# A change to a kernel

A Trainium2 kernel in Tile. Each change is traced through the code before it is run; then its result is given, and at the end why.

## The inputs

From the reference program:

~~~python
D_MODEL = 1024
BATCH = 1
SEQ = 256
DEPTH = 2
MLA_HEADS = 6
MLA_NOPE = 64
MLA_ROPE = 32
MLA_V = 64
MLA_Q_RANK = 256
MLA_KV_RANK = 128
ATTN_Q_BLOCK = 128
RET_HEADS = 5
RET_DK = 64
RET_DV = 64
RET_CHUNK = 128
MOBA_HEADS = 5
MOBA_DH = 64
MOBA_BLOCK = 256
MOBA_TOPK = 3
MOBA_Q_CHUNK = 64
ROPE_THETA = 10000.0
LN_EPS = 1e-5
RMS_EPS = 1e-6
D_FF = 2816
N_EXPERTS = 8
TOP_K = 2
D_FF_EXPERT = 3584
DN_ALPHA = (2 * DEPTH) ** 0.25
DN_BETA = (8 * DEPTH) ** -0.25
W_MLA_OUT = MLA_HEADS * MLA_V
W_RET_OUT = RET_HEADS * RET_DV
W_MOBA_OUT = MOBA_HEADS * MOBA_DH
MIX_WIDTH = W_MLA_OUT + W_RET_OUT + W_MOBA_OUT
IN_SIZES = (MLA_Q_RANK, MLA_KV_RANK, MLA_ROPE,
            RET_HEADS * RET_DK, RET_HEADS * RET_DK, RET_HEADS * RET_DV, RET_HEADS * RET_DV,
            MOBA_HEADS * MOBA_DH, MOBA_HEADS * MOBA_DH, MOBA_HEADS * MOBA_DH)
D_IN = sum(IN_SIZES)
N_DENSE = (DEPTH + 1) // 2
N_MOE = DEPTH // 2
kernel_name = "hymba_mla_retnet_moba_deepnorm_moe"
~~~

The reference program's inputs, by name, type and shape:

~~~text
x: float32 [1, 256, 1024]
ln_emb_g: float32 [1024]
ln_emb_b: float32 [1024]
w_in: float32 [2, 1024, 2656]
q_norm_g: float32 [2, 256]
kv_norm_g: float32 [2, 128]
w_uq: float32 [2, 256, 576]
w_ukv: float32 [2, 128, 768]
beta_mla: float32 [2, 384]
beta_moba: float32 [2, 320]
w_o: float32 [2, 1024, 1024]
ln1_g: float32 [2, 1024]
ln1_b: float32 [2, 1024]
ffn_w_gate: float32 [1, 1024, 2816]
ffn_w_up: float32 [1, 1024, 2816]
ffn_w_down: float32 [1, 2816, 1024]
router: float32 [1, 1024, 8]
exp_w_gate: float32 [1, 8, 1024, 3584]
exp_w_up: float32 [1, 8, 1024, 3584]
exp_w_down: float32 [1, 8, 3584, 1024]
ln2_g: float32 [2, 1024]
ln2_b: float32 [2, 1024]
~~~

## The kernel

This version passes the check below. Parts that the changes do not touch are left out, as marked.

~~~python
import math
from contextlib import ExitStack
import numpy as np
import concourse.bass as bass
import concourse.tile as tile
from concourse import mybir
from concourse._compat import with_exitstack
F32 = mybir.dt.float32
F32R = mybir.dt.float32r
BF16 = mybir.dt.bfloat16
AF = mybir.ActivationFunctionType
ALU = mybir.AluOpType
AX = mybir.AxisListType
PS = bass.MemoryType.PSUM
P = 128
D = 1024
S = 256
KD = D // P
DEPTH = 2
HA, HB, HC = 6, 5, 5
NOPE, ROPE, DV = 64, 32, 64
D_FF = 2816
NE = 8
FE = 3584
ALPHA = (2 * DEPTH) ** 0.25
LN_EPS = 1e-5
RMS_EPS = 1e-6
NEG = -1.0e30
SPL = 5
WR = (0, 0, 0, 0, 4)
EARLY = 12
WT = (3, 4)
START = (False, True, False, True)
R1, R2 = (0, 1), (0, 5)
WF = 6
HBUF = 3
NEXT = (True, False, True, False)
R3 = (0, 7)
WS = (8,3)
FENT = ((0, None, 2), (1, None, SPL))
ORDER = (0, 0, 0, 0, 1, 1, 1, 1, 1, 0, 0, 2)
LAST = (7, 6)
POOL_LO = ()
SILU_N, MULT_N, HT_N, FOLD_N = 4, 4, 4, 2
W_A = 416
W_R = 320
GU_CH = D_FF // 256
FM = FE // 512
IN_A = 0
IN_QK = IN_A + 8 * W_A
IN_QK4 = IN_QK + 8 * 512
IN_MV = IN_QK4 + 8 * 128
IN_RQ = IN_MV + 8 * W_R
IN_RK = IN_RQ + 8 * W_R
IN_RV = IN_RK + 8 * W_R
IN_RG = IN_RV + 8 * W_R
IN_ALL = IN_RG + 8 * W_R
C_MA = 0
C_AL = C_MA + 256
C_DE = C_AL + HC * 256
C_CS = C_DE + HB * 256
C_CB = C_CS + 256
C_SB = C_CB + 2 * 64
C_ALL = C_SB + 2 * 64
M_ID = 0
M_IO = M_ID + 128
M_E8 = M_IO + 128
M_UT = M_E8 + 8
M_ON = M_UT + 128
M_ALL = M_ON + 128
V_Q = 0
V_KV = V_Q + 2 * 2
V_BE = V_KV + 2
V_CA = V_BE + 2 * 8
V_SA = V_CA + 2 * 32
V_ALL = V_SA + 2 * 32
@with_exitstack
def trunk(ctx: ExitStack, tc: tile.TileContext, x, consts, mconsts, vecs, lnrows, w_in, w_uq, w_ukv, w_o,
          ffn_gu, ffn_dn, router, e_gate, e_up, e_down, out):
    nc = tc.nc
    cpool = ctx.enter_context(tc.tile_pool(name="cpool", bufs=1))
    raws = ctx.enter_context(tc.tile_pool(name="raws", bufs=ORDER.count(0)))
    spl = ctx.enter_context(tc.tile_pool(name="spl", bufs=SPL))
    small = ctx.enter_context(tc.tile_pool(name="small", bufs=3))
    acc = ctx.enter_context(tc.tile_pool(name="acc", bufs=4, space=PS))
    wps = ctx.enter_context(tc.tile_pool(name="wps", bufs=4, space=PS))
    def bank(pool, name):
        return pool.tile([P, 512], F32, tag="acc" if pool is acc else "wps", name=name)
    mc = cpool.tile([P, M_UT], F32, name="mc")
    vec = cpool.tile([P, V_ALL], F32, name="vec")
    mhalf = cpool.tile([P, 8], F32, name="mhalf")
    nc.vector.memset(mhalf, -0.5)
    ident = mc[:, M_ID:M_ID + 128]
    utb = cpool.tile([P, P], BF16, name="utb")
    onb = cpool.tile([P, P], BF16, name="onb")
    def load(t, src, eng=None):
        (eng or nc.sync).dma_start(t, src)
        return t
    def chunk(src, n, cut=2048, pools=(raws, raws), parts=1):
        segs = []
        def fetch(pool, tag, a, b, w, **kw):
            t = pool.tile([P, w], F32, tag=tag, name="raw", **kw)
            c = (b - a) // parts
            from_, o = (src, a) if len(src.shape) == 2 else (src[a // 2048], a % 2048)
            for i in range(parts):
                nc.sync.dma_start(t[:, i * c:(i + 1) * c], from_[:, o + i * c:o + (i + 1) * c])
            segs.append((a, b, t))
# ... lines 108 to 112 left out
        def cols(o, w):
            for a, b, t in segs:
                if a <= o < b:
                    return t[:, o - a:o - a + w]
# ... lines 117 to 119 left out
    def after(*ins):
        st = ExitStack()
        for i in ins:
            st.enter_context(tc.issue_after(i.ins))
        return st
    def split(src, n, lo_eng=None):
        hi = spl.tile([P, 1024], F32R, tag="whi", name="whi")
        lo = spl.tile([P, 1024], F32R, tag="wlo", name="wlo")
        ins, eng = plan.pop(0) if plan else ((), lo_eng)
        with after(*ins):
            last[0] = nc.scalar.copy(hi[:, :n], src)
            last[1] = (eng or nc.vector).tensor_tensor(lo[:, :n], src, hi.bitcast(F32)[:, :n], ALU.subtract)
        return hi, lo
    def hold_splits(*steps):
        plan.clear()
        for ins, eng, n in steps:
            plan.extend([(ins, eng)] * n)
    def mm3(o, ahi, alo, bhi, blo, start, stop):
        nc.tensor.matmul(o, ahi, bhi, start=start, stop=False)
        nc.tensor.matmul(o, ahi, blo, start=False, stop=False)
        return nc.tensor.matmul(o, alo, bhi, start=False, stop=stop)
    def transpose(o, src):
        nc.tensor.transpose(o, src, ident)
    def rpow(o, src, n):
        nc.gpsimd.tensor_tensor(o, src, mhalf[:, :n], ALU.pow)
    def ln_half(r, n, s):
        if n == 0:
            nc.gpsimd.tensor_scalar(s[:, 2:3], s[:, 0:1], -1.0 / 512, None, ALU.mult)
        jk = wps.tile([P, 512], F32, tag="wps", name="jk")
        nc.scalar.activation(jk, r[:, n * 512:(n + 1) * 512], AF.Square, bias=s[:, 2:3], accum_out=s[:, 3 + n:4 + n])
    def ln_sum(r, src, ps, s, scale=ALPHA, halves=(0, 1)):
        for n in halves:
            cs = slice(n * 512, (n + 1) * 512)
            nc.vector.scalar_tensor_tensor(r[:, cs], src[:, cs], scale, ps[n], ALU.mult, ALU.add, accum_out=s[:, n:n + 1])
            ln_half(r, n, s)
    def ln_stats(s):
        nc.vector.tensor_scalar(s[:, 5:6], s[:, 0:1], s[:, 1:2], -1.0 / D, ALU.add, ALU.mult)
        nc.vector.tensor_scalar(s[:, 6:7], s[:, 1:2], s[:, 0:1], 1.0 / D, ALU.subtract, ALU.mult)
        nc.gpsimd.tensor_tensor(s[:, 6:7], s[:, 6:7], s[:, 6:7], ALU.mult)
        nc.gpsimd.tensor_scalar(s[:, 7:8], s[:, 3:4], 1.0 / D, LN_EPS, ALU.mult, ALU.add)
        nc.gpsimd.tensor_tensor(s[:, 7:8], s[:, 7:8], s[:, 6:7], ALU.subtract)
# ... lines 161 to 173 left out
    def keep_warm(b, rhs, n, lhs=ident):
        for i in range(n):
            nc.tensor.matmul(b[:, 0:256], lhs, rhs[:, 0:256], start=True, stop=True)
    def to_T(src, rhs=None, n=0):
        pts = [bank(wps, "pt") for _ in range(2)]
        keep_warm(pts[0], rhs, n)
        for q, pt in enumerate(pts):
            for j in range(4):
                transpose(pt[:, j * P:(j + 1) * P], src[:, (4 * q + j) * P:(4 * q + j + 1) * P])
        return pts
    def split_T(pts, tt, xhi, xlo, *wait):
        t_ = slice(tt * P, (tt + 1) * P)
        with after(*wait):
            for q in range(2):
                ks = slice(4 * q, 4 * q + 4)
                pv_ = pts[q].rearrange("p (a b) -> p a b", b=P)
                i1 = nc.scalar.copy(xhi[:, ks, t_], pv_)
                i2 = nc.vector.tensor_tensor(xlo[:, ks, t_], pv_, xhi.bitcast(F32)[:, ks, t_], ALU.subtract)
        return i1, i2
    def mixer(l, pool, poolb, cst, xhi, xlo, xres, raw, rest):
        qs = [slice(tt * P, (tt + 1) * P) for tt in range(2)]
        def kx(k, tt):
            return xhi[:, k, qs[tt]], xlo[:, k, qs[tt]]
        def proj_tok(off, n, post, kq=2, tt_outer=False, raw=None, rest=None):
            raw = chunk(w_in[l, :, off:off + 8 * n], 8 * n, 4 * n if kq < 3 else 6 * n) if raw is None else raw
            bs = [bank(acc, "pj") for _ in range(2)]
            sp = {}
            def one(k, tt):
                if k % kq == 0 and k not in sp:
                    m = min(kq, 8 - k)
                    sp[k] = split(raw(k * n, m * n), m * n)
                hi, lo = sp[k - k % kq]
                c = slice((k % kq) * n, (k % kq + 1) * n)
                return mm3(bs[tt][:, :n], *kx(k, tt), hi[:, c], lo[:, c], k == 0, k == 7)
# ... lines 208 to 234 left out
        cn = pool.tile([P, 2, 416], F32, tag="cn", name="cn")
        kp = pool.tile([P, 2, 128], F32, tag="kp", name="kp")
        nc.gpsimd.memset(kp, 0.0)
        def post_A(tt, ps):
            ss = small.tile([P, 2], F32, tag="ss", name="ss")
            jk = pool.tile([P, D], BF16, tag="oa", name="jk")
            nc.scalar.activation(jk[:, 0:256], ps[:, 0:256], AF.Square, accum_out=ss[:, 0:1])
            nc.scalar.activation(jk[:, 256:384], ps[:, 256:384], AF.Square, accum_out=ss[:, 1:2])
            ms = small.tile([P, 2], F32, tag="ms", name="ms")
            nc.vector.tensor_scalar(ms[:, 0:1], ss[:, 0:1], 1.0 / 256, RMS_EPS, ALU.mult, ALU.add)
            nc.vector.tensor_scalar(ms[:, 1:2], ss[:, 1:2], 1.0 / 128, RMS_EPS, ALU.mult, ALU.add)
            rs = small.tile([P, 2], F32, tag="rs2", name="rs2")
# ... lines 247 to 251 left out
            t1 = small.tile([P, 32], F32, tag="kr1", name="kr1", bufs=1)
            t2 = small.tile([P, 32], F32, tag="kr2", name="kr2", bufs=1)
# ... lines 254 to 259 left out
        mqk = pool.tile([P, 5, 256], F32, tag="mqk", name="mqk")
        mk4 = pool.tile([64, 256], F32, tag="mk4", name="mk4")
        def post_QK(bs):
            for i, b in enumerate(bs):
                o = mqk[:, 2 * i:2 * i + 2, :].rearrange("p a b -> p (a b)")
                if i % 2:
                    nc.vector.tensor_copy(o, b)
                else:
                    nc.scalar.copy(o, b)
        def post_QK4(bs):
            nc.vector.tensor_copy(mqk[0:64, 4, :], bs[0][0:64, 0:256])
            nc.scalar.copy(mk4, bs[0][64:128, 0:256])
        proj_feat(IN_QK, 4, 2, post_QK)
        if l == 0:
            load(cst, consts)
            load(mc[:, M_IO:], mconsts[:, M_IO:M_UT])
            uo = load(pool.tile([P, 2, P], F32, tag="oa", name="uo"), mconsts[:, M_UT:])
# ... lines 277 to 279 left out
        mv = pool.tile([P, 2, W_R], F32, tag="mv_", name="mv_")
# ... lines 281 to 283 left out
        cT = [pool.tile([P, 3, 256], F32R, tag="cqT" + x, name="cT") for x in "hl"]
        def scaled_T(k, b, g):
            nc.scalar.activation(cT[0][:, k, :], b, AF.Copy, scale=g)
            nc.vector.scalar_tensor_tensor(cT[1][:, k, :], b, g, cT[0].bitcast(F32)[:, k, :], ALU.mult, ALU.subtract)
# ... lines 288 to 299 left out
        kT = poolb.tile([P, HA, 256], F32, tag="kT", name="kT")
        nc.scalar.copy(kT[64:128, :, :], b2[64:128, 256:512].unsqueeze(1).to_broadcast([64, HA, 256]))
        qT = poolb.tile([P, HA, 256], F32, tag="qT", name="qT")
# ... lines 303 to 318 left out
        va = pool.tile([P, 2, 384], F32, tag="va", name="va")
# ... lines 320 to 324 left out
        def pv(b, pT, vt, h):
            hs = slice(h * 64, (h + 1) * 64)
            nc.tensor.matmul(b[:, 384:448], pT[:, 0:P], vt[:, 0, hs], start=True, stop=False)
            nc.tensor.matmul(b[:, 448:512], pT[:, P:2 * P], vt[:, 0, hs], start=False, stop=False)
            nc.tensor.matmul(b[:, 448:512], pT[:, 2 * P:3 * P], vt[:, 1, hs], start=False, stop=True)
            return b[:, 384:512].rearrange("p (a b) -> p a b", b=64)
        exps = []
        def softmax_head(h, qT_, kT_, vt, tab, scale, og):
# ... lines 333 to 335 left out
            sm = pool.tile([P, 384], F32, tag="sm", name="sm", bufs=HBUF)
            pr = pool.tile([P, 384], F32, tag="pr", name="pr", bufs=HBUF)
            mx = small.tile([P, 2], F32, tag="mx", name="mx")
            nb = small.tile([P, 2], F32, tag="nb", name="nb")
            su = small.tile([P, 2], F32, tag="su", name="su")
            ri = small.tile([P, 2], F32, tag="ri", name="ri")
# ... lines 342 to 353 left out
            pT = pool.tile([P, 384], F32, tag="pTs", name="pTs", bufs=HBUF)
# ... lines 355 to 360 left out
        mix = [cpool.tile([P, D], F32, tag="r", name="mix", bufs=2) for _ in range(2)]
        def rms_group(og, W, moff):
            for tt in range(2):
                ov = og[:, tt].rearrange("p h d -> p (h d)")
                ss = small.tile([P, 1], F32, tag="ssg", name="ssg")
                jk = pool.tile([P, 384], F32, tag="sm", name="jk", bufs=HBUF)
                nc.scalar.activation(jk[:, :W], ov, AF.Square, accum_out=ss)
                ms = small.tile([P, 1], F32, tag="msg", name="msg")
                nc.vector.tensor_scalar(ms, ss, 1.0 / W, RMS_EPS, ALU.mult, ALU.add)
                rs = small.tile([P, 1], F32, tag="rsg", name="rsg")
                rpow(rs, ms, 1)
                nc.vector.tensor_scalar_mul(mix[tt][:, moff:moff + W], ov, rs)
        def pair(t, base_q, last):
            def f(h):
                if h == 4:
                    return last
                r = slice((h % 2) * 64, (h % 2) * 64 + 64)
                return t[r, base_q + h // 2, :]
            return f
        mq_f = pair(mqk, 0, mqk[0:64, 4, :])
        mk_f = pair(mqk, 2, mk4)
        rqk = pool.tile([P, 2, 640], F32, tag="uq", name="rqk")
        def rope(tt, ps, off):
# ... lines 384 to 386 left out
            t12 = pool.tile([P, 2, 5, 64], F32, tag="cn", name="rt", bufs=1)
# ... lines 388 to 397 left out
        oc = pool.tile([P, 2, HC, 64], F32, tag="oc", name="oc")
# ... lines 399 to 401 left out
        oa = pool.tile([P, 2, HA, 64], F32, tag="oa", name="oa")
# ... lines 403 to 405 left out
        rT = pool.tile([P, 5, 256], F32, tag="mqk", name="rT")
        rk4 = pool.tile([64, 256], F32, tag="mk4", name="rk4")
# ... lines 408 to 420 left out
        rv = pool.tile([P, 2, W_R], F32, tag="mv_", name="rv")
        proj_tok(IN_RV, W_R, lambda tt, ps: nc.scalar.copy(rv[:, tt, :], ps[:, :W_R]), kq=3)
        rg = pool.tile([P, 2, W_R], F32, tag="cqTh", name="rg")
        def gate(tt, ps):
            with after(exps[-1]):
                nc.scalar.activation(rg[:, tt, :], ps[:, :W_R], AF.Silu)
        proj_tok(IN_RG, W_R, gate, kq=3)
        ob_ = pool.tile([P, 2, HB, 64], F32, tag="oc", name="ob_")
        gmv = pool.tile([P, 2, HB, 2], F32, tag="gmv", name="gmv")
        for h in range(HB):
# ... lines 431 to 433 left out
            pT = pool.tile([P, 384], F32, tag="pTs", name="pTs", bufs=HBUF)
# ... lines 435 to 438 left out
            for tt in range(2):
                st = small.tile([P, 6], F32, tag="gst", name="gst", bufs=2)
                nc.vector.bn_stats(st, ob_[:, tt, h, :])
                nc.vector.bn_aggr(gmv[:, tt, h, :], st)
        for tt in range(2):
            ve = small.tile([P, 5], F32, tag="gve", name="gve")
            nc.vector.tensor_scalar_add(ve, gmv[:, tt, :, 1], RMS_EPS)
            rs = small.tile([P, 5], F32, tag="grs", name="grs")
# ... lines 447 to 452 left out
    def mixer_out(l, pool, mix, xres):
        qs = [slice(tt * P, (tt + 1) * P) for tt in range(2)]
        mhi = pool.tile([P, KD, S], F32R, tag="qT", name="mhi")
        mlo = pool.tile([P, KD, S], F32R, tag="kT", name="mlo")
        def turn(ks, tt, *wait):
            with after(*wait):
                pt = bank(wps, "mt")
                for j, k in enumerate(ks):
                    transpose(pt[:, j * P:(j + 1) * P], mix[tt][:, k * P:(k + 1) * P])
                for j, k in enumerate(ks):
                    be = vec[:, V_BE + 8 * l + k:V_BE + 8 * l + k + 1]
                    hv = mhi[:, k, qs[tt]]
                    nc.scalar.activation(hv, pt[:, j * P:(j + 1) * P], AF.Copy, scale=be)
                    nc.vector.scalar_tensor_tensor(mlo[:, k, qs[tt]], pt[:, j * P:(j + 1) * P], be,
                                                   hv.bitcast(F32), ALU.mult, ALU.subtract)
        for ks in ((0, 1, 2), (3, 4)):
# ... lines 469 to 471 left out
        raw = [chunk(w_o[l, :, 4096 * c:4096 * (c + 1)], 4096) for c in range(2)]
        i = None
        for ks in ((0,), (1,), (2,), (3,), (4,), (5, 6, 7)):
# ... lines 475 to 483 left out
    def residual(ob, xres):
        o = []
        for tt in range(2):
            r = cpool.tile([P, D], F32, tag="r", name="r", bufs=2)
            sums = small.tile([P, 10], F32, tag="sums", name="sums")
            ln_sum(r, xres[tt], ob[tt], sums)
            o.append((r, sums))
        return o
    def ffn(pool, xhi, xlo, xres, nxt):
        hts = [[None, None] for _ in range(2)]
        def hh_t(x, j):
            if hts[x][j // 11] is None:
                hts[x][j // 11] = pool.tile([P, 11, S], F32R, tag="h%s%d" % (("hi", "lo")[x], j // 11), name="ht")
            return hts[x][j // 11][:, j % 11, :]
        ob = [[bank(acc, "fo") for _ in range(2)] for _ in range(2)]
        def gu(c):
# ... lines 500 to 512 left out
            for j in range(2):
                sg = pool.tile([P, 256], F32, tag="sg", name="sg", bufs=2)
                nc.scalar.activation(sg, bs[j][:, 0:256], AF.Silu)
                hh = pool.tile([P, 256], F32, tag="hh", name="hh", bufs=2)
# ... lines 517 to 519 left out
        draw = {}
        def down(js, then=None):
            sp = {}
            for j in js:
                c = j // 4
                if c not in draw:
                    nj = min(4, 22 - 4 * c)
                    draw[c] = chunk(ffn_dn[:, 4096 * c:4096 * c + 1024 * nj], 1024 * nj)
                sp[j] = split(draw[c](j % 4 * D, D), D)
            for tt in range(2):
                t_ = slice(tt * P, (tt + 1) * P)
                for n in range(2):
                    for j in js:
                        cs = slice(n * 512, n * 512 + 512)
                        mm3(ob[tt][n], hh_t(0, j)[:, t_], hh_t(1, j)[:, t_], sp[j][0][:, cs], sp[j][1][:, cs], j == 0, j == 21)
                    if then:
                        then(tt, n)
# ... lines 537 to 543 left out
        def then(tt, n):
            if n == 0:
                r = cpool.tile([P, D], F32, tag="r", name="r", bufs=2)
                sums = small.tile([P, 10], F32, tag="sums", name="sums")
                o.append((r, sums))
            if (tt, n) == (1, 0):
                nxt.turn()
            ln_sum(o[tt][0], xres[tt], ob[tt], o[tt][1], halves=(n,))
            if (tt, n) == (0, 1):
                nxt.norm(o[0])
        down([18, 19, 20, 21], then)
        return o
    def moe(pool, raws2, raws3, r, gb, rw):
# ... lines 557 to 559 left out
        def mchunk(src, parts=1):
            pools = []
            for _ in range(2):
                i = nchunk[0]
                nchunk[0] += 1
                pools.append((pool, "xg") if i == EARLY else (raws, raws2, raws3)[ORDER[(i - (i > EARLY)) % 12]])
            return chunk(src, 4096, pools=pools, parts=parts)
        def sm8(name, n=NE, dt=F32):
            return pool.tile([P, 2, n], dt, tag=name, name=name)
        def hh_t():
            return pool.tile([P, 512], F32, tag="hh", name="hh", bufs=2)
# ... lines 571 to 573 left out
        lint = pool.tile([P, NE], mybir.dt.int32, tag="lint", name="lint")
        posds = []
        fold = pool.tile([P, P], F32R, tag="fold", name="fold")
# ... lines 577 to 582 left out
        for tt in range(2):
# ... lines 584 to 596 left out
            lts = pool.tile([NE, P], F32, tag=("pm", "pTm")[tt], name="lts")
# ... lines 598 to 600 left out
            lg = pool.tile([P, NE], F32, tag="lg", name="lg", bufs=2)
# ... lines 602 to 607 left out
        for tt in range(2):
            lg = lgs[tt]
            def top(src, v, nm):
                nc.vector.tensor_reduce(v[:, tt], src, AX.X, ALU.max)
                eq = pool.tile([P, NE], F32, tag=nm + "e", name="eq", bufs=2)
                nc.vector.scalar_tensor_tensor(eq, src, v[:, tt], e8, ALU.is_equal, ALU.mult)
                m = pool.tile([P, 1], F32, tag=nm + "m", name="m", bufs=2)
                nc.vector.tensor_reduce(m, eq, AX.X, ALU.max)
                return eq, m
            eq, m = top(lg, v0, "a")
            nc.vector.tensor_scalar(s0[:, tt], eq, m, None, ALU.is_equal)
            l2 = pool.tile([P, NE], F32, tag="l2", name="l2", bufs=2)
# ... lines 620 to 634 left out
        def gather(pr):
            pm = pool.tile([P, 2, 256], F32R, tag="pm", name="pm")
# ... lines 637 to 642 left out
            xgs = [pool.tile([P, KD, P, 2], F32R, tag="xg", name="xg", bufs=3) for j in range(2)]
            def part(k2):
                for hl, src in enumerate((xth, xtl)):
                    b = bank(acc, "gx")
                    for kk in range(2):
                        k = 2 * k2 + kk
                        for tt in range(2):
                            nc.tensor.matmul(b[:, kk * 256:(kk + 1) * 256], src[:, tt, k * P:(k + 1) * P], pm[:, tt, :],
                                             start=(kk == 0 and tt == 0), stop=(kk == 1 and tt == 1))
                    bv = b.rearrange("p (a b) -> p a b", b=256)
                    for j in range(2):
                        o = xgs[j][:, 2 * k2:2 * k2 + 2, :, hl]
                        if j == 0:
                            nc.vector.tensor_copy(o, bv[:, :, 0:P])
                        else:
                            nc.scalar.copy(o, bv[:, :, P:256])
            return pm, xgs, part
        def counts():
            cmax = pool.tile([P, 1], F32, tag="cmax", name="cmax")
            nc.vector.tensor_reduce(cmax, pc[:, 16:24], AX.X, ALU.max)
            cint = pool.tile([P, 1], mybir.dt.int32, tag="cint", name="cint")
            nc.vector.tensor_copy(cint, cmax)
            return cint
        def weights():
            dv, ex, w0, w1, gt = sm8("dv", 1), sm8("ex", 1), sm8("w0", 1), sm8("w1", 1), sm8("gt")
            nc.vector.tensor_tensor(dv, v1, v0, ALU.subtract)
            nc.scalar.activation(ex, dv, AF.Exp)
            nc.vector.tensor_scalar_add(w0, ex, 1.0)
            nc.vector.reciprocal(w0, w0)
            nc.vector.tensor_tensor(w1, ex, w0, ALU.mult)
            nc.vector.tensor_tensor(gates, s0, w0.to_broadcast([P, 2, NE]), ALU.mult)
            nc.vector.tensor_tensor(gt, s1, w1.to_broadcast([P, 2, NE]), ALU.mult)
            nc.vector.tensor_tensor(gates, gates, gt, ALU.add)
            lf, posd = sm8("s1"), sm8("gt")
            for tt in range(2):
                nc.vector.tensor_scalar(lf[:, tt], pc[:, 16:24], 64.5, 64.0, ALU.is_le, ALU.mult)
                nc.vector.memset(lf[:, tt, 0:1], 0.0)
            nc.vector.tensor_copy(lint, lf[:, 0])
            nc.vector.tensor_tensor(posd, posm, lf, ALU.add)
            posds.append(posd)
        def gather2(pr, pm, xgs):
            gs = pool.tile([P, 2], F32, tag="gs", name="gs")
            pT = pool.tile([P, 2, 2, P], F32R, tag="pTm", name="pTm")
            for j in range(2):
                for tt in range(2):
                    nc.vector.tensor_scalar(pm[:, tt, j * P + 64:(j + 1) * P], iota[:, 64:P],
                                            posds[0][:, tt, 2 * pr + j:2 * pr + j + 1], None, ALU.is_equal)
            pmf = pm.bitcast(F32)
            for j in range(2):
                b = bank(acc, "gsb")
                for tt in range(2):
                    nc.tensor.matmul(b[:, 256:264], pmf[:, tt, j * P:(j + 1) * P], gates[:, tt, :], start=(tt == 0), stop=False)
                for tt in range(2):
                    nc.tensor.matmul(b[:, tt * P:(tt + 1) * P], pmf[:, tt, j * P:(j + 1) * P], ident, start=False, stop=(tt == 1))
                nc.vector.tensor_copy(gs[:, j:j + 1], b[:, 256 + 2 * pr + j:257 + 2 * pr + j])
                nc.scalar.copy(pT[:, j, :, :], b[:, 0:256].rearrange("p (a b) -> p a b", b=P))
            return [(gs[:, j:j + 1], pT[:, j]) for j in range(2)]
        nsplit = [0]
        later = []
        def defer(n, fn):
            later.append([n, fn])
        def msplit(src):
            i_ = nsplit[0]
            nsplit[0] += 1
            pool_lo = i_ % 12 in POOL_LO
            t = split(src, 1024, nc.gpsimd if pool_lo else nc.vector)
            if not pool_lo:
                dve[0] = last[1]
            for q in list(later):
                q[0] -= 1
                if q[0] == 0:
                    later.remove(q)
                    q[1]()
            return t
        dve = [None]
        few = [None] * NE
        def load_few(e):
            few[e] = nc.tensor.value_load(lint[0:1, e:e + 1], min_val=0, max_val=64)
        def either(e, heavy, light):
            if few[e] is None:
                return heavy()
            with tc.If(few[e] == 0) as cmp:
                heavy()
            with cmp.Else():
                light()
        def folded(e, b, fl):
            if few[e] is not None:
                with tc.If(few[e] != 0):
                    nc.tensor.matmul(b, fold, fl[0], start=False, stop=True, skip_group_check=True)
        def gate_up(e, m, xg, part=None, mid=None):
            hh = hh_t()
            bs = [bank(wps, "eg") for _ in range(2)]
            dyn = few[e] is not None
            if part:
                part(0)
            def copy_for_fold(g, fl):
                with after(last[0]):
                    fl.append(pool.tile([P, 512], F32R, tag="fl", name="fl"))
                    nc.scalar.copy(fl[0], bs[g])
            fls = [[], []]
            for g, w in enumerate((e_gate, e_up)):
                raw = mchunk(w[e, m], 2 if g == 1 and (e, m) == LAST else 1)
                for q in range(2):
                    if part and g == 0:
                        sp = []
                        for k in range(4 * q, 4 * q + 4):
                            if k % 2 == 0:
                                if k < 6:
                                    part(k // 2 + 1)
                                sp.append(msplit(raw(k * 512, 1024)))
                            cs = slice((k % 2) * 512, (k % 2 + 1) * 512)
                            mm3(bs[g], xg[:, k, :, 0], xg[:, k, :, 1], sp[-1][0][:, cs], sp[-1][1][:, cs], k == 0, k == 7)
                        continue
                    sp = [msplit(raw(k * 512, 1024)) for k in (4 * q, 4 * q + 2)]
                    parts_ = [(k, sp[k // 2 % 2][0][:, k % 2 * 512:k % 2 * 512 + 512],
                               sp[k // 2 % 2][1][:, k % 2 * 512:k % 2 * 512 + 512]) for k in range(4 * q, 4 * q + 4)]
                    def heavy():
                        for k, hi, lo in parts_:
                            mm3(bs[g], xg[:, k, :, 0], xg[:, k, :, 1], hi, lo, k == 0, k == 7)
                    def light():
                        for k, hi, lo in parts_:
                            x2 = xg[:, k, 0:64, :].rearrange("p a b -> p (a b)")
                            nc.tensor.matmul(bs[g], x2, hi, start=(k == 0), stop=False)
                            nc.tensor.matmul(bs[g], x2, lo, start=False, stop=(k == 7))
                    either(e, heavy, light)
                    if g == 1 and q == 0:
                        folded(e, bs[0], fls[0])
                if dyn:
                    if g == 0 or (e, m) != LAST:
                        defer(FOLD_N, lambda g=g: copy_for_fold(g, fls[g]))
                    else:
                        copy_for_fold(g, fls[g])
                if g == 0:
                    if mid:
                        mid()
                    def silu():
                        with after(last[0]):
                            nc.scalar.activation(hh, bs[0], AF.Silu)
                    defer(SILU_N, silu)
            def mult():
                with after(dve[0]):
                    nc.vector.tensor_tensor(hh, bs[1], hh, ALU.mult)
            def fold_up():
                folded(e, bs[1], fls[1])
                if (e, m) == LAST:
                    mult()
            if e == 0 and m == 0:
                mult()
            elif (e, m) != LAST:
                defer(MULT_N, mult)
            return hh, fold_up
        def turn(hh, n, o=0):
            b = bank(acc, "ht")
            for j in range(4):
                transpose(b[:, j * P:(j + 1) * P], hh[:, j * P:(j + 1) * P])
            ht = wk[:, o:o + 1024].rearrange("p (a b c) -> p a b c", b=2, c=P)
            def halves():
                bv = b.rearrange("p (a b) -> p a b", b=P)
                with after(last[0]):
                    nc.scalar.copy(ht[:, :, 0], bv)
                with after(dve[0]):
                    nc.vector.tensor_tensor(ht[:, :, 1], bv, ht[:, :, 0].bitcast(F32), ALU.subtract)
            if n:
                defer(n, halves)
            else:
                halves()
            return ht
        def down(e, m, ht, yb, fold_up=None, hook=None):
            raw = mchunk(e_down[e, m], 2 if e == NE - 1 and m >= FM - 2 else 1)
            for q in range(2):
                sp = [msplit(raw(j * D, D)) for j in (2 * q, 2 * q + 1)]
                def heavy():
                    for j in (2 * q, 2 * q + 1):
                        hi, lo = sp[j % 2]
                        for n in range(2):
                            cs = slice(n * 512, n * 512 + 512)
                            mm3(yb[n], ht[:, j, 0], ht[:, j, 1], hi[:, cs], lo[:, cs], m == 0 and j == 0, m == FM - 1 and j == 3)
                def light():
                    for j in (2 * q, 2 * q + 1):
                        h2 = ht[:, j].rearrange("p a b -> p (a b)")[:, 0:256:2]
                        for n in range(2):
                            for i in range(2):
                                nc.tensor.matmul(yb[n], h2, sp[j % 2][i][:, n * 512:n * 512 + 512],
                                                 start=(m == 0 and j == 0 and i == 0), stop=(m == FM - 1 and j == 3 and i == 1))
                either(e, heavy, light)
                if q == 0 and fold_up:
                    fold_up()
            if hook:
                hook()
        def scaled(yb, gs, swap):
            ys_ = []
            for n in range(2):
                o = 1024 * (n if swap else 1 - n)
                yh, yl = [wk[:, o + 512 * i:o + 512 + 512 * i] for i in range(2)]
                nc.scalar.activation(yh, yb[n], AF.Copy, scale=gs)
                nc.vector.scalar_tensor_tensor(yl, yb[n], gs, yh.bitcast(F32), ALU.mult, ALU.subtract)
                ys_.append((yh, yl))
            return ys_
        def scatter(e, ys_, pT):
            for n in range(2):
                for tt in range(2):
                    b = bank(acc, "sc")
                    nc.tensor.matmul(b, pT[:, tt, :], ys_[n][0], start=True, stop=False)
                    nc.tensor.matmul(b, pT[:, tt, :], ys_[n][1], start=False, stop=True)
                    if e == NE - 1:
                        ln_sum(ya[tt], ya[tt], {n: b}, fsums[tt], 1.0, (n,))
                    else:
                        cs = slice(n * 512, (n + 1) * 512)
                        nc.vector.tensor_tensor(ya[tt][:, cs], ya[tt][:, cs], b, ALU.add)
        def ln_rows_bc2():
            o = pool.tile([P, 2, D], F32, tag="xg", name="gb", bufs=3)
            rows = pool.tile([1, 2, D], F32, tag="xg", name="row", bufs=3)
            for n in range(2):
                load(rows[:, n], lnrows[8 + n:9 + n, :])
                nc.gpsimd.partition_broadcast(o[:, n], rows[:, n])
            return [o[:, n] for n in range(2)]
        def overflow():
            cnt = nc.values_load(cint[0:1, 0:1], min_val=0, max_val=S)
            with tc.If(cnt > P):
                wf = raws3.tile([P, 2048], F32, tag="raw", name="wf")
                with tc.For_i(0, NE) as e:
                    pc2 = pool.tile([P, 2, 1], F32, tag="pc2", name="pc2")
                    nc.vector.tensor_copy(pc2, posm[:, :, bass.ds(e, 1)])
                    gc2 = pool.tile([P, 2, 1], F32, tag="gc2", name="gc2")
                    nc.vector.tensor_copy(gc2, gates[:, :, bass.ds(e, 1)])
                    nc.vector.tensor_scalar_add(pc2, pc2, -float(P))
                    pmT = pool.tile([P, 2, 2, P], F32, tag="pm", name="pm2")
# ... lines 870 to 872 left out
                    gs = pool.tile([P, 2], F32, tag="gs2", name="gs2")
# ... lines 874 to 893 left out
                    for m in range(FM):
# ... lines 895 to 910 left out
                        for j in range(4):
                            for n in range(2):
                                nc.tensor.matmul(y2[n], ht[:, j, :], raw(j * D + n * 512, 512),
                                                 start=(m == 0 and j == 0), stop=(m == FM - 1 and j == 3))
                    for n in range(2):
                        yf = wf[:, 512:1024]
                        nc.vector.tensor_scalar_mul(yf, y2[n], gs[:, 0:1])
                        for tt in range(2):
                            b = bank(wps, "sc2")
                            nc.tensor.matmul(b, pT[:, tt, :], yf, start=True, stop=True)
                            cs = slice(n * 512, (n + 1) * 512)
                            nc.vector.tensor_tensor(ya[tt][:, cs], ya[tt][:, cs], b, ALU.add)
                for tt in range(2):
                    for n in range(2):
                        nc.vector.tensor_reduce(fsums[tt][:, n:n + 1], ya[tt][:, n * 512:(n + 1) * 512], AX.X, ALU.add)
                        ln_half(ya[tt], n, fsums[tt])
        post = prev = None
        sc = {}
        half = {0: gather(0)}
        fsums = [small.tile([P, 10], F32, tag="sums", name="sums") for _ in range(2)]
        yb = {}
        ht = [None]
        def finish(e, m, ht, fold_up=None, hook=None):
            nonlocal post
            if m == 0:
                yb[e] = [bank(acc, "y") for _ in range(2)]
            down(e, m, ht, yb[e], fold_up, hook)
            if m == FM - 1:
                gs, pT = sc[e // 2][e % 2]
                ys_ = scaled(yb[e], gs, e == NE - 1)
                post = lambda: scatter(e, ys_, pT)
        for e in range(NE):
            pr = e // 2
            for m in range(FM):
                def mid():
                    nonlocal post
                    if post is not None:
                        post()
                        post = None
                    if m == 1 and e % 2 == 0:
                        sc[pr] = gather2(pr, *half[pr][:2])
                    if prev is not None:
                        ht[0] = turn(prev[2], HT_N)
                hh, fold_up = gate_up(e, m, half[pr][1][e % 2], half[0][2] if e == 0 and m == 0 else None, mid)
                if e == 0 and m == 0:
                    cint = counts()
                    weights()
                    for tt in range(2):
                        nc.scalar.activation(ya[tt], ya[tt], AF.Copy, scale=ALPHA)
                if prev is not None:
                    h2 = [ht[0]]
                    finish(*prev[:2], ht[0], fold_up, (lambda: h2.append(turn(hh, 0, 1024))) if (e, m) == LAST else None)
                if m == 3 and e == NE - 1:
                    gb = ln_rows_bc2()
                if m == 3 and e < NE - 1:
                    load_few(e + 1)
                if m == 3 and e % 2 == 1 and e < NE - 1:
                    half[pr + 1] = gather(pr + 1)
                    for k2 in range(4):
                        half[pr + 1][2](k2)
                prev = (e, m, hh)
        finish(*prev[:2], h2[1])
        post()
        overflow()
# ... lines 975 to 980 left out
    x3p = ctx.enter_context(tc.tile_pool(name="x3p", bufs=3))
    def x3(dt, name, shape=(P, KD, S)):
        return x3p.tile(list(shape), dt, tag="x3", name=name)
    def gb_load(i):
        t = x3(F32, "gb", (P, 2, D))
        return [load(t[:, n, :], lnrows[2 * i + n:2 * i + n + 1, :].partition_broadcast(P)) for n in range(2)]
    with tc.tile_pool(name="pre", bufs=1, reuse_waits="tile") as pre:
        cst = pre.tile([P, C_ALL], F32, name="cst")
        gb = None
        r = None
        def win_a(l):
            return chunk(w_in[l, :, IN_A:IN_A + 8 * W_A], 8 * W_A, 4 * W_A, parts=2)
        class Enter:
            def __init__(self, gb):
                self.gb, self.xres, self.pts = gb, [], []
            def norm(self, r):
                ln_stats(r[1])
                tt = len(self.xres)
                xr = pre.tile([P, D], F32, tag="xr%d" % tt, name="xr")
                self.xres.append(xr)
                return ln_norm(*r, self.gb, xr, xr)[1]
            def turn(self, warm=0, late=False, wait=()):
                tt = len(self.pts)
                if tt == 0:
                    self.x = x3(F32R, "xhi"), x3(F32R, "xlo")
                with after(*wait):
                    self.pts.append(to_T(self.xres[tt], self.xres[0], warm))
                if not late:
                    return self.split(tt)
            def split(self, tt, *wait):
                return split_T(self.pts[tt], tt, *self.x, *wait)
            def out(self, ins, *steps):
                hold_splits(*((ins if i else (), e, n) for i, e, n in steps))
                return (*self.x, self.xres)
        def start(mp):
            z = mp.tile([P, 256], F32, tag="mk4", name="z")
            nc.gpsimd.memset(z, 0.0)
            keep_warm(bank(wps, "kw"), z, WS[0], z[:, 0:P])
            xin = [cpool.tile([P, D], F32, tag="r", name="r", bufs=2) for _ in range(2)]
# ... lines 1020 to 1028 left out
            def stats(tt):
                st = small.tile([P, 2, 6], F32, tag="xst", name="xst", bufs=2)
                mv = small.tile([P, 4], F32, tag="xmv", name="xmv", bufs=2)
                for n in range(2):
                    nc.vector.bn_stats(st[:, n, :], xin[tt][:, n * 512:(n + 1) * 512])
                nc.vector.bn_aggr(mv[:, 0:2], st)
                nc.gpsimd.tensor_scalar_add(mv[:, 2:3], mv[:, 1:2], LN_EPS)
                rpow(mv[:, 3:4], mv[:, 2:3], 1)
                return mv
            def norm(tt, mv):
                xr = pre.tile([P, D], F32, tag="xr%d" % tt, name="xr")
                xres.append(xr)
                for n in range(2):
                    cs = slice(n * 512, (n + 1) * 512)
                    nc.vector.scalar_tensor_tensor(xr[:, cs], xin[tt][:, cs], mv[:, 0:1], gb[n], ALU.subtract, ALU.mult)
                for n in range(2):
                    cs = slice(n * 512, (n + 1) * 512)
                    i = nc.vector.scalar_tensor_tensor(xr[:, cs], xr[:, cs], mv[:, 3:4], gb[2 + n], ALU.mult, ALU.add)
                return i
            def second(i):
                with after(last[1]):
                    norm(1, mv1)
            def third(i):
                with after(i):
                    pt = to_T(xres[1])
                split_T(pt, 1, xhi, xlo)
# ... lines 1055 to 1062 left out
        for l in range(DEPTH):
            with tc.tile_pool(name="mixb%d" % l, bufs=1, reuse_waits="tile") as mpb:
              with tc.tile_pool(name="mix%d" % l, bufs=1, reuse_waits="tile") as mp:
                if l == 0:
                    raw, xx, rest = start(mp)
                else:
                    raw = win_a(l)
                    nxt.norm(r[1])
                    hold_splits(*(((), nc.gpsimd if g else None, 1) for g in NEXT))
                    xx, rest = (*nxt.x, nxt.xres), {R3: lambda i: nxt.turn(wait=(i,))}
                mix = mixer(l, mp, mpb, cst, *xx, raw, rest)
              r = mixer_out(l, mpb, mix, xx[2])
              gb = gb_load(1 if l == 0 else 3)
            if l == 0:
                with tc.tile_pool(name="ffn", bufs=1, reuse_waits="tile") as fp:
# ... lines 1078 to 1085 left out
    rw = load(cpool.tile([P, KD, NE], F32, tag="rw", name="rw"), router, nc.gpsimd)
    with tc.tile_pool(name="moe", bufs=1, reuse_waits="tile") as mp, tc.tile_pool(name="raws3", bufs=ORDER.count(2), reuse_waits="tile") as raws3, \
            tc.tile_pool(name="raws2", bufs=ORDER.count(1), reuse_waits="tile") as raws2:
# ... lines 1089 to 1106 left out
    def tabs(dim):
        pos = np.arange(S, dtype=f)
        inv = (f(10000.0) ** (-np.arange(0, dim, 2, dtype=f) / f(dim))).astype(f)
        ang = (pos[:, None] * inv[None, :]).astype(f)
        return np.cos(ang.astype(np.float64)).astype(f), np.sin(ang.astype(np.float64)).astype(f)
# ... lines 1112 to 1132 left out
def _kp(a):
    k = a.shape[0] // P
    return np.ascontiguousarray(a.reshape(k, P, a.shape[1]).transpose(1, 0, 2))
# ... lines 1136 to 1176 left out
def kernel(**inputs):
# ... lines 1178 to 1181 left out
    for name, a in _layout({k: np.asarray(v) for k, v in inputs.items()}).items():
        a = np.ascontiguousarray(a)
        arrays["in_" + name] = a
        args.append(nc.dram_tensor("in_" + name, a.shape, mybir.dt.from_np(a.dtype), kind="ExternalInput").ap())
    args.append(nc.dram_tensor("out_0", (1, S, D), F32, kind="ExternalOutput").ap())
# ... lines 1187 to 1191 left out
~~~

## The check

Each version is built for the chip and then run in the instruction-level simulator with its race detector on. The run must end, and the outputs must be finite and agree with the reference within bounds. A version can fail by a data race, a semaphore race, a deadlock, NaN or inf, wrong values, a read of memory that it has not written, or a refusal by the build. The simulator fills memory that was never written with NaN and refuses most reads of bytes that still belong to an earlier tile. Tile gives a tile its slot at its first write; tiles of one tag take their slots in the order in which the code first writes them, while other ready work may be reordered; a deadlock over slots is found when the kernel is built.

## Change 1, to the kernel above

~~~diff
--- before.py
+++ after.py
@@ -41,7 +41,7 @@
 ORDER = (0, 0, 0, 0, 1, 1, 1, 1, 1, 0, 0, 2)
 LAST = (7, 6)
 POOL_LO = ()
-SILU_N, MULT_N, HT_N, FOLD_N = 4, 4, 4, 2
+SILU_N, MULT_N, HT_N, FOLD_N = 5, 5, 4, 2
 W_A = 416
 W_R = 320
 GU_CH = D_FF // 256
@@ -725,53 +725,53 @@
                 heavy()
             with cmp.Else():
                 light()
-        def folded(e, b, fl):
-            if few[e] is not None:
-                with tc.If(few[e] != 0):
-                    nc.tensor.matmul(b, fold, fl[0], start=False, stop=True, skip_group_check=True)
+        def fold_in(b, fl):
+            if fl:
+                nc.tensor.matmul(b, fold, fl[0], start=False, stop=True, skip_group_check=True)
         def gate_up(e, m, xg, part=None, mid=None):
             hh = hh_t()
             bs = [bank(wps, "eg") for _ in range(2)]
             dyn = few[e] is not None
             if part:
                 part(0)
-            def copy_for_fold(g, fl):
+            fls = [[], []]
+            def copy_for_fold(g):
                 with after(last[0]):
-                    fl.append(pool.tile([P, 512], F32R, tag="fl", name="fl"))
-                    nc.scalar.copy(fl[0], bs[g])
-            fls = [[], []]
+                    fls[g].append(pool.tile([P, 512], F32R, tag="fl", name="fl"))
+                    nc.scalar.copy(fls[g][0], bs[g])
             for g, w in enumerate((e_gate, e_up)):
                 raw = mchunk(w[e, m], 2 if g == 1 and (e, m) == LAST else 1)
-                for q in range(2):
-                    if part and g == 0:
-                        sp = []
-                        for k in range(4 * q, 4 * q + 4):
-                            if k % 2 == 0:
-                                if k < 6:
-                                    part(k // 2 + 1)
-                                sp.append(msplit(raw(k * 512, 1024)))
-                            cs = slice((k % 2) * 512, (k % 2 + 1) * 512)
-                            mm3(bs[g], xg[:, k, :, 0], xg[:, k, :, 1], sp[-1][0][:, cs], sp[-1][1][:, cs], k == 0, k == 7)
-                        continue
-                    sp = [msplit(raw(k * 512, 1024)) for k in (4 * q, 4 * q + 2)]
-                    parts_ = [(k, sp[k // 2 % 2][0][:, k % 2 * 512:k % 2 * 512 + 512],
-                               sp[k // 2 % 2][1][:, k % 2 * 512:k % 2 * 512 + 512]) for k in range(4 * q, 4 * q + 4)]
-                    def heavy():
-                        for k, hi, lo in parts_:
-                            mm3(bs[g], xg[:, k, :, 0], xg[:, k, :, 1], hi, lo, k == 0, k == 7)
-                    def light():
-                        for k, hi, lo in parts_:
-                            x2 = xg[:, k, 0:64, :].rearrange("p a b -> p (a b)")
-                            nc.tensor.matmul(bs[g], x2, hi, start=(k == 0), stop=False)
-                            nc.tensor.matmul(bs[g], x2, lo, start=False, stop=(k == 7))
+                sp = []
+                def four(q):
+                    for k in (0, 2, 4, 6)[2 * q:2 * q + 2]:
+                        if part and g == 0 and k < 6:
+                            part(k // 2 + 1)
+                        sp.append(msplit(raw(k * 512, 1024)))
+                def heavy(ks=range(KD)):
+                    for k in ks:
+                        cs = slice(k % 2 * 512, k % 2 * 512 + 512)
+                        mm3(bs[g], xg[:, k, :, 0], xg[:, k, :, 1], sp[k // 2][0][:, cs], sp[k // 2][1][:, cs], k == 0, k == 7)
+                def light():
+                    for k in range(KD):
+                        if g == 1 and k == 6:
+                            fold_in(bs[0], fls[0])
+                        cs = slice(k % 2 * 512, k % 2 * 512 + 512)
+                        x2 = xg[:, k, 0:64, :].rearrange("p a b -> p (a b)")
+                        nc.tensor.matmul(bs[g], x2, sp[k // 2][0][:, cs], start=(k == 0), stop=False)
+                        nc.tensor.matmul(bs[g], x2, sp[k // 2][1][:, cs], start=False, stop=(k == 7))
+                if dyn:
+                    four(0)
+                    four(1)
                     either(e, heavy, light)
-                    if g == 1 and q == 0:
-                        folded(e, bs[0], fls[0])
+                else:
+                    for q in range(2):
+                        four(q)
+                        heavy(range(4 * q, 4 * q + 4))
                 if dyn:
                     if g == 0 or (e, m) != LAST:
-                        defer(FOLD_N, lambda g=g: copy_for_fold(g, fls[g]))
+                        defer(FOLD_N, lambda g=g: copy_for_fold(g))
                     else:
-                        copy_for_fold(g, fls[g])
+                        copy_for_fold(g)
                 if g == 0:
                     if mid:
                         mid()
@@ -782,15 +782,11 @@
             def mult():
                 with after(dve[0]):
                     nc.vector.tensor_tensor(hh, bs[1], hh, ALU.mult)
-            def fold_up():
-                folded(e, bs[1], fls[1])
-                if (e, m) == LAST:
-                    mult()
             if e == 0 and m == 0:
                 mult()
             elif (e, m) != LAST:
                 defer(MULT_N, mult)
-            return hh, fold_up
+            return hh, (lambda: fold_in(bs[1], fls[1])), mult
         def turn(hh, n, o=0):
             b = bank(acc, "ht")
             for j in range(4):
@@ -807,25 +803,32 @@
             else:
                 halves()
             return ht
-        def down(e, m, ht, yb, fold_up=None, hook=None):
+        def down(e, m, ht, yb, fold_up=None, fe=None, hook=None):
             raw = mchunk(e_down[e, m], 2 if e == NE - 1 and m >= FM - 2 else 1)
-            for q in range(2):
-                sp = [msplit(raw(j * D, D)) for j in (2 * q, 2 * q + 1)]
-                def heavy():
-                    for j in (2 * q, 2 * q + 1):
-                        hi, lo = sp[j % 2]
-                        for n in range(2):
-                            cs = slice(n * 512, n * 512 + 512)
-                            mm3(yb[n], ht[:, j, 0], ht[:, j, 1], hi[:, cs], lo[:, cs], m == 0 and j == 0, m == FM - 1 and j == 3)
-                def light():
-                    for j in (2 * q, 2 * q + 1):
-                        h2 = ht[:, j].rearrange("p a b -> p (a b)")[:, 0:256:2]
-                        for n in range(2):
-                            for i in range(2):
-                                nc.tensor.matmul(yb[n], h2, sp[j % 2][i][:, n * 512:n * 512 + 512],
-                                                 start=(m == 0 and j == 0 and i == 0), stop=(m == FM - 1 and j == 3 and i == 1))
+            sp = []
+            def heavy(js=range(4)):
+                for j in js:
+                    for n in range(2):
+                        cs = slice(n * 512, n * 512 + 512)
+                        mm3(yb[n], ht[:, j, 0], ht[:, j, 1], sp[j][0][:, cs], sp[j][1][:, cs], m == 0 and j == 0, m == FM - 1 and j == 3)
+            def light():
+                for j in range(4):
+                    if j == 3 and fold_up and fe == e:
+                        fold_up()
+                    h2 = ht[:, j].rearrange("p a b -> p (a b)")[:, 0:256:2]
+                    for n in range(2):
+                        for i in range(2):
+                            nc.tensor.matmul(yb[n], h2, sp[j][i][:, n * 512:n * 512 + 512],
+                                             start=(m == 0 and j == 0 and i == 0), stop=(m == FM - 1 and j == 3 and i == 1))
+            if few[e] is not None:
+                sp.extend(msplit(raw(j * D, D)) for j in range(4))
                 either(e, heavy, light)
-                if q == 0 and fold_up:
+            else:
+                for q in range(2):
+                    sp.extend(msplit(raw(j * D, D)) for j in (2 * q, 2 * q + 1))
+                    heavy((2 * q, 2 * q + 1))
+            if fold_up and fe != e and few[fe] is not None:
+                with tc.If(few[fe] != 0):
                     fold_up()
             if hook:
                 hook()
@@ -930,11 +933,11 @@
         fsums = [small.tile([P, 10], F32, tag="sums", name="sums") for _ in range(2)]
         yb = {}
         ht = [None]
-        def finish(e, m, ht, fold_up=None, hook=None):
+        def finish(e, m, ht, fold_up=None, fe=None, hook=None):
             nonlocal post
             if m == 0:
                 yb[e] = [bank(acc, "y") for _ in range(2)]
-            down(e, m, ht, yb[e], fold_up, hook)
+            down(e, m, ht, yb[e], fold_up, fe, hook)
             if m == FM - 1:
                 gs, pT = sc[e // 2][e % 2]
                 ys_ = scaled(yb[e], gs, e == NE - 1)
@@ -951,7 +954,7 @@
                         sc[pr] = gather2(pr, *half[pr][:2])
                     if prev is not None:
                         ht[0] = turn(prev[2], HT_N)
-                hh, fold_up = gate_up(e, m, half[pr][1][e % 2], half[0][2] if e == 0 and m == 0 else None, mid)
+                hh, fold_up, mult = gate_up(e, m, half[pr][1][e % 2], half[0][2] if e == 0 and m == 0 else None, mid)
                 if e == 0 and m == 0:
                     cint = counts()
                     weights()
@@ -959,7 +962,10 @@
                         nc.scalar.activation(ya[tt], ya[tt], AF.Copy, scale=ALPHA)
                 if prev is not None:
                     h2 = [ht[0]]
-                    finish(*prev[:2], ht[0], fold_up, (lambda: h2.append(turn(hh, 0, 1024))) if (e, m) == LAST else None)
+                    def hook():
+                        mult()
+                        h2.append(turn(hh, 0, 1024))
+                    finish(*prev[:2], ht[0], fold_up, e, hook if (e, m) == LAST else None)
                 if m == 3 and e == NE - 1:
                     gb = ln_rows_bc2()
                 if m == 3 and e < NE - 1:
~~~

### Trace

1. Hunks in order.
 - Constants: `SILU_N` and `MULT_N` go from 4 to 5; `HT_N` stays 4 and `FOLD_N` stays 2. These count `msplit` calls before a deferred function is traced.
 - `folded` becomes `fold_in(b, fl)`, with no `If` of its own. It touches an `eg` bank, `fold` and an `fl` tile.
 - `gate_up`: four splits are held in `sp` (tags `whi`/`wlo`, 5 slots each), then one `either` for each g when `dyn`. Otherwise two halves of two splits each run straight. The gate fold moves inside `light` at k == 6 of g == 1.
 - `gate_up` now returns `hh`, a fold lambda and `mult`; the old `fold_up` also called `mult` for LAST.
 - `down`: four splits and one `either` when `few[e]` is set. The up fold sits in `light` at j == 3 if `fe == e`, otherwise in a separate `If`.
 - `finish` and its caller pass `fe`; the LAST hook calls `mult()` and then `turn`.

2. How deferral counts. `defer(n, fn)` appends `[n, fn]`. Each `msplit` does `split(...)`, then `q[0] -= 1` for every entry, and runs an entry at 0. So `defer(5, silu)` traces silu just after the fifth following split. Neither `four`, `heavy` nor `mult` flushes the list.

3. Split slots. Can four held splits exhaust `bufs=SPL`=5? With `dyn`, splits 1 to 4 are written and read inside the single `either`. The next group's first split takes the fifth slot, and the second waits for the readers of the earliest slot, which were traced before it. Nothing in the held set waits on a later split. The raw chunk is read only by its splits. This closes.

4. Gate fold, middle trip, e=3, m=2. After g=0, `defer(2, copy_for_fold)` is entered, then `mid()`, then `defer(5, silu)`.
 - g=1 splits 1 and 2: the copy of `bs[0]` fires at 2 and `fls[0]` has one tile.
 - Splits 3 and 4 follow, then `either`. `light` at k == 6 finds `fls[0]` filled and adds onto `bs[0]`.
 - silu has 5-4=1 left and fires at the first split of `down`, after the fold.
 So 5 is needed here: at 4, silu would read the bank before the fold. The lambda binds `g=g`, so the right bank is copied.

5. Does the fold add into the bank properly? It uses `start=False`. The Trainium skill's PSUM page says such a matmul adds where the written bit is set. The bits of `bs[0]` were set by its own `start=True` group, and `bs[1]` accumulates in another bank, since two live tiles do not share one. The fold at k == 6 therefore adds to `bs[0]`. This closes.

6. Up fold, same trip. After g=1, `defer(2, copy_for_fold(1))` and `defer(5, mult)` are entered. The four splits of `down` fire silu at the first and the copy at the second, leaving mult at 1. `light` at j == 3 folds into `bs[1]`. mult fires at the first split of the next `gate_up`, before that call's `mid()` runs `turn(prev[2], HT_N)`. The order silu, fold, mult, transpose holds.

7. Change of expert, e=1, m=0, prev=(0,6). `few[0]` is None, so `down` runs straight. `fe`=1 differs from 0 and `few[1]` was loaded at (0,3), so the `If` after the splits folds, and mult comes later. For e=2 and prev (1,6), `light` skips the fold by `fe == e` and the separate `If` supplies it. This closes.

8. LAST, (7,6). `copy_for_fold(1)` is called at once and no mult is deferred. `down` for (7,5) has four splits, so silu fires at the first of them. The fold is in `light`, and the hook then calls `mult()` and `turn(hh, 0, 1024)`. `h2[1]` is appended before `finish(*prev[:2], h2[1])`. This closes.

9. First trip, e=0, m=0. Here `few[0]` is None, so `dyn` is false.
 - g=0 runs `four(0)`, `heavy`, `four(1)`, `heavy`. `part(0)` came before, and parts 1, 2 and 3 come at k=0, 2 and 4, so k pairs 2 and 3 are written before use. The four splits happen before silu is deferred.
 - `mid()` finds `post` None and `prev` None, and the m == 1 test is false: no splits.
 - `defer(5, silu)` is entered.
 - g=1 runs four splits. The count goes 5, 4, 3, 2, 1. silu has not fired.
 - Then come the lines `if e == 0 and m == 0:` and `mult()`, immediate.
 
10. Who wrote `hh` before that `mult()`? `hh = hh_t()` only makes the tile. The single writer ahead of mult is meant to be `nc.scalar.activation(hh, bs[0], AF.Silu)` inside silu. With `SILU_N` = 4 it fired at the fourth g=1 split, just before mult. Now mult is `nc.vector.tensor_tensor(hh, bs[1], hh, ALU.mult)` on a tile with no write, so its input `hh` is read before any write of this tile. `after(dve[0])` adds only an order behind the last subtract; it does not trace silu.

11. Could another split come between? Between g=1's last split and `mult()` no split comes: `heavy` issues only matmuls, and `if dyn` and `if g == 0` are false. `counts()` and `weights()` come after `gate_up` returns. With `prev` None there is no `finish`. silu finally fires at the first split of (0,1), after mult in program order. Dependencies follow traced accesses, so it becomes a later writer of `hh` and cannot be moved ahead of the read. It also overwrites the product, leaving silu(gate) without the up factor, which would be wrong even if the read were let through.

12. Do the left-out lines alter this? `hh_t` is printed, with tag `hh` and two slots. Whatever used the slot earlier, this tile itself has no earlier write. The slot holds either fill or an earlier tile's bytes, and both make the read bad.

13. Weighing. The new grouping, folds, expert changes and LAST order close. The fault is certain on every schedule and comes first, in expert 0's first block: mult reads `hh` before silu has written it, because five splits are needed and only four occur. The forecast is a read of a tile never written; NaN and the lost up factor would only be consequences.

Verdict before the run: it reads memory that it has not written, or goes out of bounds (chance of passing: 3 in 100).

### Result

The version read memory that it had not written, or went out of bounds.

~~~text
RuntimeError: Attempt to read data for sbuf tensor hh_5044 (id: 782) accessed memory that's potentially conflicting with
  - hh_4966 (line 570, id: 762)
~~~

## Trying a fix

Steps 9 to 11 found it: first-trip `mult()` reads `hh` before `silu` is traced. The reader is likely hh_5044 (id 782); hh_4966 (id 762), made at line 570, is the slot's earlier tile. The first trip needs a count of four.

~~~diff
--- before.py
+++ after.py
@@ -779,5 +779,5 @@
                         with after(last[0]):
                             nc.scalar.activation(hh, bs[0], AF.Silu)
-                    defer(SILU_N, silu)
+                    defer(4 if e == 0 and m == 0 else SILU_N, silu)
             def mult():
                 with after(dve[0]):
~~~

The four up splits of the first trip now bring `silu` to zero, so `hh` is written before the immediate `mult()` and before the transposes of trip (0,1). That trip has no fold, so the gate bank is complete by then. Every other trip keeps five, which its folds need. The remaining risk is a later fault in the merged branches or the five split slots; recounted, both close. Chance of passing: 88 in 100.

The patched version passed the check.

The run confirms that silu must be traced before the immediate `mult()` of the first trip; it was not run on a chip. The patch cures the fault and gives up only the longer silu deferral there. One correction: "Every other trip keeps five, which its folds need" is false for expert 0's later trips, where `few[0]` is None and nothing folds; five is only harmless there. Also, hh_5044 is the tile that is read, and `mult` is its reader; the message does not name the trip, but the patch changes the first trip alone and passed.

## Why change 1 failed

The deciding rule comes from the code and the message: a write has to be traced before the read that needs it, since Tile draws a dependency on accesses traced earlier, and `after(dve[0])` does not trace silu. Before the change a `SILU_N` of 4 matched the four g == 1 splits. By the code a chip would be harmed too: mult would multiply stale bytes, and silu, traced later, would overwrite the product.

The trace in hindsight. Steps 9 to 11 decided it, and they hold. Step 3 is wrong in saying that the four splits are written inside the single `either`: `four(0)` and `four(1)` write them before it, and only the matmuls that read them are inside; its conclusion about the slots stands. Step 12 left open what the slot held; the message settles it as an earlier tile of the same tag, whose line is the `return` line of `hh_t`; the call that made it is not printed. The reasoning of steps 4 and 6, that the folded blocks need 5, agrees with the patched version, which keeps 5 there and passed the check.

To carry over. When a deferral measured in calls is lengthened, count the calls that occur before every consumer, above all before an immediate one, as in the first block here, where a special case bypasses the consumer's own deferral.
